# A change to a kernel

A Trainium2 kernel in Tile. Each change is traced through the code before it is run; then its result is given, and at the end why.

## The inputs

From the reference program:

~~~python
D_MODEL = 1024
BATCH = 1
SEQ = 1024
DEPTH = 1
CHUNK = 64
D_POOL = D_MODEL // 2
POOL_WINDOWS = (2, 4, 8, 16)
POOL_GROUPS = len(POOL_WINDOWS)
POOL_GC = D_POOL // POOL_GROUPS
D_MLSTM = D_MODEL // 2
N_HEADS = 4
HEAD_DIM = D_MLSTM // N_HEADS
CONV_K = 4
N_GROUPS = 4
EXPERTS_PER_GROUP = 8
N_EXPERTS = N_GROUPS * EXPERTS_PER_GROUP
TOP_K = 2
D_EXPERT = D_MODEL // 2
MOE_BLOCK = 128
EPS = 1e-6
SPLIT_SIZES = (D_POOL, D_MLSTM, D_MLSTM, D_MLSTM, D_MLSTM, N_HEADS, N_HEADS, D_MODEL, D_MODEL)
N_IN = sum(SPLIT_SIZES)
kernel_name = "hybrid_pool_mlstm_hmoe_block"
_drawn_inputs = setup_inputs
def setup_inputs(seed: int = 0) -> dict:
    key = jax.random.key(seed)
    ks = jax.random.split(key, 24)
    nrm = jax.random.normal
    f32 = jnp.float32
    x = nrm(ks[0], (BATCH, SEQ, D_MODEL), f32)
    g_mix = 1.0 + 0.1 * nrm(ks[1], (DEPTH, D_MODEL), f32)
    w_in = nrm(ks[2], (DEPTH, D_MODEL, N_IN), f32) * D_MODEL ** -0.5
    b_i = 0.1 * nrm(ks[3], (DEPTH, N_HEADS), f32)
    b_f = jnp.linspace(3.0, 6.0, N_HEADS, dtype=f32)[None] + 0.1 * nrm(ks[4], (DEPTH, N_HEADS), f32)
    b_if = jnp.concatenate([b_i, b_f], axis=-1)
    conv_q = nrm(ks[5], (DEPTH, CONV_K, D_MLSTM), f32) * CONV_K ** -0.5
    conv_k = nrm(ks[6], (DEPTH, CONV_K, D_MLSTM), f32) * CONV_K ** -0.5
    g_head = 1.0 + 0.1 * nrm(ks[7], (DEPTH, D_MLSTM), f32)
    w_pool = nrm(ks[8], (DEPTH, POOL_GROUPS, POOL_GC, POOL_GC), f32) * POOL_GC ** -0.5
    pool_scale = 1.0 + 0.1 * nrm(ks[9], (DEPTH, D_POOL), f32)
    w_br_a = nrm(ks[10], (DEPTH, D_POOL, D_MODEL), f32) * D_POOL ** -0.5
    w_br_b = nrm(ks[11], (DEPTH, D_MLSTM, D_MODEL), f32) * D_MLSTM ** -0.5
    w_out = nrm(ks[12], (DEPTH, D_MODEL, D_MODEL), f32) * D_MODEL ** -0.5
    g_ffn = 1.0 + 0.1 * nrm(ks[13], (DEPTH, D_MODEL), f32)
    w_rg = nrm(ks[14], (DEPTH, D_MODEL, N_GROUPS), f32) * D_MODEL ** -0.5
    b_rg = 0.01 * nrm(ks[15], (DEPTH, N_GROUPS), f32)
    w_re = nrm(ks[16], (DEPTH, D_MODEL, N_EXPERTS), f32) * D_MODEL ** -0.5
    b_re = 0.01 * nrm(ks[17], (DEPTH, N_EXPERTS), f32)
    w_e_gate = nrm(ks[18], (DEPTH, N_EXPERTS, D_MODEL, D_EXPERT), f32) * D_MODEL ** -0.5
    w_e_up = nrm(ks[19], (DEPTH, N_EXPERTS, D_MODEL, D_EXPERT), f32) * D_MODEL ** -0.5
    w_e_down = nrm(ks[20], (DEPTH, N_EXPERTS, D_EXPERT, D_MODEL), f32) * D_EXPERT ** -0.5
    g_final = 1.0 + 0.1 * nrm(ks[21], (D_MODEL,), f32)
    return {"x": x, "g_mix": g_mix, "w_in": w_in, "b_if": b_if, "conv_q": conv_q,
            "conv_k": conv_k, "g_head": g_head, "w_pool": w_pool, "pool_scale": pool_scale,
            "w_br_a": w_br_a, "w_br_b": w_br_b, "w_out": w_out, "g_ffn": g_ffn,
            "w_rg": w_rg, "b_rg": b_rg, "w_re": w_re, "b_re": b_re, "w_e_gate": w_e_gate,
            "w_e_up": w_e_up, "w_e_down": w_e_down, "g_final": g_final}
def setup_inputs(seed=0):
    import zlib
    import numpy as np
    out = dict(_drawn_inputs(seed))
    spreads = {}
    factors = {'b_rg': 42.114, 'b_re': 6.237}
    for name, (base, spread) in spreads.items():
        noise = np.random.default_rng([zlib.crc32(name.encode()), seed]).standard_normal(out[name].shape)
        drawn = base * np.exp(spread * noise) if base else spread * noise
        out[name] = __import__('jax').numpy.asarray(drawn.astype(out[name].dtype))
    for name, factor in factors.items():
        out[name] = (out[name] * factor).astype(out[name].dtype)
    return out
~~~

## The kernel

This version passes the check below. Parts that the changes do not touch are left out, as marked.

~~~python
from contextlib import ExitStack
import concourse.bass as bass
import concourse.tile as tile
from concourse import mybir
from concourse.bass import ds
from concourse.masks import make_identity
from concourse._compat import with_exitstack
F32 = mybir.dt.float32
F32R = mybir.dt.float32r
BF = mybir.dt.bfloat16
I32 = mybir.dt.int32
U32 = mybir.dt.uint32
AF = mybir.ActivationFunctionType
OP = mybir.AluOpType
AX = mybir.AxisListType
P = 128
S = 1024
D = 1024
KT = D // P
TT = S // P
HS = 512
TH = HS // P
DP = 512
H = 4
DH = 128
NE = 32
NG = 4
EG = 8
FE = 512
# ... lines 30 to 34 left out
def kernel_body(
    ctx: ExitStack, tc: tile.TileContext,
    x, g_mix, w_in, b_if, conv_q, conv_k, g_head, w_pool, pool_scale, w_br_a, w_br_b, w_out,
    g_ffn, w_rg, b_rg, w_re, b_re, w_gate, w_up, w_down, g_final, out, dbg=None,
):
    nc = tc.nc
    dbg = dbg or (lambda name, ap: None)
    PSUM = bass.MemoryType.PSUM
    xf = x.rearrange("b s d -> (b s) d")
    of = out.rearrange("b s d -> (b s) d")
    w_in = w_in[0]
    w_br_a, w_br_b, w_out = w_br_a[0], w_br_b[0], w_out[0]
    w_gate, w_up, w_down = w_gate[0], w_up[0], w_down[0]
    cp = ctx.enter_context(tc.tile_pool(name="cp", bufs=1))
    dram = ctx.enter_context(tc.tile_pool(name="dram", bufs=1, space=bass.MemoryType.DRAM))
    xtd = dram.tile([S, D], F32, name="xtd")
    x1d = dram.tile([S, D], F32, name="x1d")
    yd = dram.tile([2 * S, D], F32, name="yd")
    def bcast(row, n):
        return bass.AP(tensor=row.tensor, offset=row.offset, ap=[[0, P], [1, n]])
    identf = cp.tile([P, P], F32, name="identf")
    iotaf = cp.tile([P, P], F32, name="iotaf")
    pcol = cp.tile([P, 1], F32, name="pcol")
    gates = cp.tile([P, TT, 2], F32, name="gates")
# ... lines 59 to 61 left out
    dst = cp.tile([P, NE], I32, name="dst")
    nov_i = cp.tile([1, 1], I32, name="nov_i")
    etab = cp.tile([P, 16], F32, name="etab")
    btab = cp.tile([P, 16], F32, name="btab")
    etab_i = cp.tile([1, 16], I32, name="etab_i")
    dn = ctx.enter_context(ExitStack())
    cd = dn.enter_context(tc.tile_pool(name="cd", bufs=1))
# ... lines 69 to 79 stand in the diff
        return pp.tile(shape, F32, name=name, tag="acc", bufs=4)
    def mps(shape, name):
        return pp.tile(shape, F32, name=name, tag="mps", bufs=4)
    xr = [t4([P, D], F32, f"xr{t}") for t in range(2)]
    gmixb = cd.tile([P, D], F32, name="gmixb", tag="gb", bufs=2)
    nc.sync.dma_start(xr[0], xf[0:P])
# ... lines 86 to 95 stand in the diff
    iota_i = t2([P, P], I32, "iota_i")
# ... lines 97 to 106 stand in the diff
        nc.vector.tensor_copy(identb, identf)
        nc.vector.tensor_scalar(maskn, jp, 0.0, NEG, op0=OP.is_lt, op1=OP.mult)
        nc.vector.tensor_scalar(ustrict, jp, 0.0, None, op0=OP.is_gt)
        nc.vector.tensor_copy(iotaf, iota_i)
        nc.vector.tensor_copy(pcol, pcol_i)
        for n, sr in ((0, conv_q), (1, conv_k)):
            nc.sync.dma_start(chv[16 * n:16 * n + 16], sr[0].rearrange("j (c p) -> (j c) p", p=P))
        nc.sync.dma_start(chv[32:36], pool_scale[0].rearrange("(c p) -> c p", p=P))
        nc.sync.dma_start(chv[36:44], g_ffn[0].rearrange("(c p) -> c p", p=P))
        nc.sync.dma_start(gheadb, bcast(g_head[0], DP))
        tpc = mps([P, 44], "tpc")
        nc.tensor.transpose(tpc, chv, identf[0:44, 0:44])
        nc.vector.tensor_scalar(chn[:, 0:32], tpc[:, 0:32], 0.5, None, op0=OP.mult)
        nc.vector.tensor_copy(chn[:, 32:44], tpc[:, 32:44])
        nc.sync.dma_start(wpl_r, w_pool[0].rearrange("g c d -> c g d"))
        split(wpl_h, wpl_l, wpl_r)
# ... lines 123 to 140 stand in the diff
    nc.gpsimd.memset(enc, 0.0)
    tp1 = cd.tile([P, TT], F32, name="tp1")
    for t in range(TT):
        nc.gpsimd.memset(tp1[:, t:t + 1], float(t + 1))
# ... lines 145 to 151 stand in the diff
        ti = sm.tile(shape, I32, name=pool_name + "i", tag="ni" + str(shape[1]))
        if fast:
            nc.scalar.activation(y, v, AF.Sqrt)
            nc.vector.reciprocal(y, y)
        else:
            nc.vector.tensor_single_scalar(ti, v.bitcast(I32), 1, op=OP.logical_shift_right)
            nc.vector.tensor_scalar(y.bitcast(I32), ti, -1, 0x5F3759DF, op0=OP.mult, op1=OP.add)
        n = 1 if fast else 3
        for it in range(n):
            nc.vector.tensor_tensor(a, y, y, op=OP.mult)
            nc.vector.scalar_tensor_tensor(a, a, -0.5, v, op0=OP.mult, op1=OP.mult)
            nc.vector.scalar_tensor_tensor(out_ap if it == n - 1 else y, a, 1.5, y, op0=OP.add, op1=OP.mult)
    def split(hi, lo, src):
        nc.scalar.activation(hi, src, AF.Copy)
        nc.vector.tensor_tensor(lo, src, hi.bitcast(F32), op=OP.subtract)
# ... lines 167 to 181 stand in the diff
        nc.tensor.matmul(o, al, bh, start=False, stop=last)
    st = {}
    man = ctx.enter_context(ExitStack())
    man.enter_context(tc.manual_schedule(engines={mybir.EngineType.PE}))
    def p0(hf, t):
# ... lines 187 to 201 left out
        ss = sm.tile([P, 1], F32, name=f"ss{g}", tag="ss")
        nc.scalar.activation(xn, xt, AF.Square, accum_out=ss)
        rs = sm.tile([P, 1], F32, name=f"rs{g}", tag="rs")
# ... lines 205 to 207 left out
        for i in range(2):
            tp = mps([P, 4, P], f"htp{g}{i}")
            for k in range(4):
                kk = 4 * i + k
                nc.tensor.transpose(tp[:, k, :], xn[:, kk * P:(kk + 1) * P], identf)
            split(st["hh", hf][i][:, :, t * P:(t + 1) * P], st["hl", hf][i][:, :, t * P:(t + 1) * P], tp)
    def zT(hf, o, piece):
        wh, wl = piece
        hh, hl = st["hh", hf], st["hl", hf]
# ... lines 217 to 226 stand in the diff
            split(ifh[:, :, 32 * a:32 * a + 4], ifl[:, :, 32 * a:32 * a + 4], raw[:, :, 4 * a:4 * a + 4])
        ifp = acc([P, HS], f"ifp{hf}")
        zT(hf, ifp, (ifh, ifl))
        i_s = t2([H, HS], F32, f"i_s{hf}")
        f_s = t2([H, HS], F32, f"f_s{hf}")
        nc.scalar.activation(i_s, ifp[0:H], AF.Identity, bias=bi[:, 0:1])
        nc.scalar.activation(f_s, ifp[32:32 + H], AF.Identity, bias=bi[:, 1:2])
# ... lines 234 to 237 left out
        nc.vector.scalar_tensor_tensor(f_s, f_s, 0.0, e_s, op0=OP.min, op1=OP.subtract)
        b_s = t2([H, HS], F32, f"b_s{hf}")
        for c in range(TH):
            cs = slice(c * P, (c + 1) * P)
# ... lines 242 to 251 stand in the diff
        for c in range(TH):
            cs = slice(c * P, (c + 1) * P)
            mp_ = mprev if c == 0 else m_s[:, c * P - 1:c * P]
            nc.vector.tensor_scalar(rows[32:32 + H, cs], r_s[:, cs], mp_, None, op0=OP.add)
            nc.vector.tensor_scalar(rows[96:96 + H, cs], rows[0:H, cs], r_s[:, (c + 1) * P - 1:(c + 1) * P],
                                    None, op0=OP.add)
        nc.vector.tensor_copy(mprev, m_s[:, HS - 1:HS])
        st["rows"], st["r"] = rows, r_s
    def u_cols(hf):
        rows = st["rows"]
# ... lines 262 to 281 stand in the diff
        if n == 0 and h == 0:
            st["qk"] = [blk([P, H, HS], F32, f"q{hf}"), blk([P, H, HS], F32, f"k{hf}")]
        o = acc([P, HS], f"z{hf}{n}{h}")
        zT(hf, o, wcol(w_in, C_Q + (n * H + h) * P, KT, f"wq{hf}{n}{h}"))
        zt = t2([P, HS + 3], F32, f"zt{hf}{n}{h}")
        zi = n * H + h
        nc.gpsimd.tensor_copy(zt[:, 0:3], zhist[:, zi, :])
# ... lines 289 to 300 left out
    def u_vo(hf, n, ch):
# ... lines 302 to 308 left out
        hh, hl = st["hh", hf], st["hl", hf]
        c0 = C_V if n == 0 else C_O
        o = [acc([P, 2, 256], f"vo{hf}{n}{ch}{i}") for i in range(2)]
        for kh in range(2):
            wh, wl = wpiece(
# ... lines 314 to 333 left out
        cs = slice(c * P, (c + 1) * P)
# ... lines 335 to 357 left out
            nc.vector.tensor_tensor(kw, ktp, st["wst"][:, c, :][:, :, None].to_broadcast([P, H, P]), op=OP.mult)
            st["kw", c] = kw
    def ml_b(hf, c):
        g = hf * TH + c
        cs = slice(c * P, (c + 1) * P)
        qT, kT = st["qk"]
        v1, wint, dec, pm = st["v1"], st["wint"], st["dec"], st["pm", c]
        C_prev = st.get("C")
        nm = m2([P, H, 130], f"nm{g}")
        for h2 in range(2):
# ... lines 368 to 379 left out
            if g:
                nc.vector.tensor_tensor(nm[:, hs2, 0:129], nm[:, hs2, 0:129], itp[:, :, 0:129], op=OP.add)
            else:
# ... lines 383 to 389 stand in the diff
                    h = 2 * h2 + i
                    nc.tensor.matmul(cps[:, i, 0:129], kw[:, h, :], v1[:, c, h, 0:129], start=True, stop=True)
                for i in range(2):
                    h = 2 * h2 + i
                    if g:
                        nc.vector.scalar_tensor_tensor(C_new[:, h, 0:129], C_prev[:, h, 0:129], dec[:, c, h:h + 1],
                                                       cps[:, i, 0:129], op0=OP.mult, op1=OP.add)
# ... lines 397 to 418 stand in the diff
        for h in range(H):
            nc.vector.tensor_scalar(hm[:, h, :], nm[:, h, 0:P], mv[:, h, 0:1], sc[:, h:h + 1],
                                    op0=OP.subtract, op1=OP.mult)
        nc.vector.tensor_tensor(hm, hm, st["go"][:, c, :].rearrange("p (h e) -> p h e", e=P), op=OP.mult)
        st["hm", c] = hm
    def ml_c(hf, c):
        g = hf * TH + c
        cs = slice(c * P, (c + 1) * P)
# ... lines 427 to 465 left out
        wh, wl = piece
# ... lines 467 to 470 left out
    def u_ga(hf, c):
# ... lines 472 to 479 left out
        yo = acc([P, HS], f"ya{hf}{c}")
        branch(yo, st["bp"], c % 2, st["plh"], st["pll"])
        nc.vector.scalar_tensor_tensor(st["ma", c // 4][:, c % 4, :], th, 1.0, yo, op0=OP.add, op1=OP.mult)
    def u_gb(hf, c):
# ... lines 484 to 492 left out
        yo = acc([P, HS], f"yb{hf}{c}")
        branch(yo, st["bp"], c % 2, st["hmh"], st["hml"])
        mt = t2([P, HS], F32, f"mt{hf}{c}")
        nc.vector.scalar_tensor_tensor(mt, th, 1.0, yo, op0=OP.add, op1=OP.mult)
        nc.vector.tensor_tensor(mt, mt, st["ma", c // 4][:, c % 4, :], op=OP.add)
        split(st["mgh", c // 4][:, c % 4, :], st["mgl", c // 4][:, c % 4, :], mt)
    def p4_start(hf):
        st["gffn"] = cd.tile([P, D], F32, name=f"gffnb{hf}", tag="gb", bufs=2)
# ... lines 501 to 508 left out
        st["x1"] = [x1p[t // 2][:, t % 2, :] for t in range(TH)]
        for t in range(TH):
            g = hf * TH + t
            nc.sync.dma_start(st["x1"][t], xf[g * P:(g + 1) * P])
        st["ssq"] = sm.tile([P, TH, 2], F32, name=f"ssq{hf}", tag="ssq", bufs=1)
    def finish(hf, t, ch, o):
        g = hf * TH + t
# ... lines 516 to 522 stand in the diff
    def rt_tr(hf, t, k2):
        g = hf * TH + t
        if k2 == 0:
            st["xT", t] = t4([P, KT, P], F32, f"xqT{g}")
        tp = mps([P, 4, P], f"xtp{g}{k2}")
        for k in range(4):
            nc.tensor.transpose(tp[:, k, :], st["x1"][t][:, (4 * k2 + k) * P:(4 * k2 + k + 1) * P], identf)
# ... lines 530 to 537 left out
    def wo_stream(ch, kk):
        if kk == 0:
            st["oo"] = [acc([P, 512], f"wo0{ch}{t}") for t in range(TH)]
        wh, wl = wpiece(wo_src(ch, kk), [2, 512], f"wo{ch}{kk}")
# ... lines 542 to 550 left out
    def wo_load(ch):
        woh = [blk([P, 4, 512], F32R, f"woh{ch}{i}") for i in range(2)]
        wol = [blk([P, 4, 512], F32R, f"wol{ch}{i}") for i in range(2)]
        for kk in range(4):
            rw = wp.tile([P, 2, 512], F32, name=f"wor{ch}{kk}", tag="raw", bufs=3)
# ... lines 556 to 575 left out
        rs = sm.tile([P, TH], F32, name=f"frs{hf}", tag="frs", bufs=1)
# ... lines 577 to 613 left out
    def rt_rank(hf):
        hg = slice(hf * TH, hf * TH + TH)
        rs, lg, g8, e8, ef, eh, both = st["rt"]
# ... lines 617 to 631 left out
        if hf == 0:
            for t in range(TH):
                nc.vector.tensor_tensor(prevsum, prevsum, both[:, t, :], op=OP.add)
    def rt_xq(hf):
        rs = st["rt"][0]
# ... lines 637 to 643 stand in the diff
        rs, lg, g8, e8, ef, eh, both = st["rt"]
        ng = sm.tile([P, TH, 4], F32, name=f"ng{hf}", tag="ng", bufs=1)
        ge = sm.tile([P, TH, NG], F32, name=f"ge{hf}", tag="ge", bufs=1)
        nc.vector.tensor_tensor(ge, lg[:, :, 4:8], b3(g8[:, :, 0:1], [P, TH, NG]), op=OP.subtract)
        nc.scalar.activation(ge, ge, AF.Exp)
        nc.vector.reduce_sum(ng[:, :, 0:1], ge, axis=AX.X)
        nc.vector.tensor_tensor(ng[:, :, 1:2], e8[:, :, 1:2], e8[:, :, 0:1], op=OP.subtract)
        nc.scalar.activation(ng[:, :, 1:2], ng[:, :, 1:2], AF.Exp)
        nc.vector.scalar_tensor_tensor(ng[:, :, 0:1], ng[:, :, 1:2], 1.0, ng[:, :, 0:1], op0=OP.add, op1=OP.mult)
        nc.vector.reciprocal(ng[:, :, 0:1], ng[:, :, 0:1])
        nc.vector.tensor_tensor(ng[:, :, 1:2], ng[:, :, 1:2], ng[:, :, 0:1], op=OP.mult)
        nc.vector.tensor_tensor(ng[:, :, 2:3], ng[:, :, 0:1], ng[:, :, 1:2], op=OP.add)
        nc.vector.tensor_tensor(ng[:, :, 3:4], ef[:, :, 0:1], ef[:, :, 1:2], op=OP.is_lt)
        nc.vector.tensor_tensor(ng[:, :, 0:1], ng[:, :, 0:1], ng[:, :, 1:2], op=OP.subtract)
# ... lines 658 to 663 stand in the diff
    for t in range(TH):
        p0(0, t)
    late_consts()
    for hf in range(2):
# ... lines 668 to 709 left out
        if hf == 0:
            for ch in range(2):
                for kk in range(4):
                    wo_stream(ch, kk)
                    if kk % 2:
# ... lines 715 to 723 stand in the diff
                if t:
                    rt_tr(1, t - 1, 1)
# ... lines 726 to 728 left out
            rt_top(1)
            rt_rank(1)
# ... lines 731 to 747 stand in the diff
    idp = mps([P, 3, NE], "idp")
    for n in range(2 * TT):
        nc.tensor.matmul(idp.rearrange("p a e -> p (a e)"), ohr[:, n // 2, n % 2, :],
                         enc[:, n // 2, n % 2, :, :].rearrange("p a e -> p (a e)"),
                         start=n == 0, stop=n == 2 * TT - 1)
    decode(idp, NE, src, dst, sm, "id")
    cnp = mps([P, NE], "cnp")
# ... lines 755 to 800 stand in the diff
            tp = mq.tile([P, 4, P], F32, name=f"tp{e}{k2}", tag="tr", bufs=2)
# ... lines 802 to 931 stand in the diff
def kernel(**inputs):
    import numpy as _np
# ... lines 934 to 939 left out
    for name in _INS:
        a = _np.ascontiguousarray(inputs[name])
        arrays[f"in_{name}_dram"] = a
        args.append(nc.dram_tensor(f"in_{name}_dram", a.shape, _mybir.dt.from_np(a.dtype), kind="ExternalInput").ap())
    for i, (shape, dtype) in enumerate(_OUTS):
        dt = _mybir.dt.from_np(_np.dtype(dtype))
        args.append(nc.dram_tensor(f"out_{i}_dram", shape, dt, kind="ExternalOutput").ap())
# ... lines 947 to 950 left out
~~~

## The check

Each version is built for the chip and then run in the instruction-level simulator with its race detector on. The run must end, and the outputs must be finite and agree with the reference within bounds. A version can fail by a data race, a semaphore race, a deadlock, NaN or inf, wrong values, a read of memory that it has not written, or a refusal by the build. The simulator fills memory that was never written with NaN and refuses most reads of bytes that still belong to an earlier tile. Tile gives a tile its slot at its first write; tiles of one tag take their slots in the order in which the code first writes them, while other ready work may be reordered; a deadlock over slots is found when the kernel is built.

## Change 1, to the kernel above

~~~diff
--- before.py
+++ after.py
@@ -69,11 +69,13 @@
     b8 = dn.enter_context(tc.tile_pool(name="b8", bufs=12))
     wp = dn.enter_context(tc.tile_pool(name="wp", bufs=2))
     sm = dn.enter_context(tc.tile_pool(name="sm", bufs=2))
+    phs = ctx.enter_context(ExitStack())
+    ph = phs.enter_context(tc.tile_pool(name="ph", bufs=1, side="right"))
     pp = dn.enter_context(tc.tile_pool(name="pp", bufs=1, space=PSUM))
     def blk(shape, dt, name):
         return b8.tile(shape, dt, name=name, tag="b8")
     def t2(shape, dt, name):
-        return sm.tile(shape, dt, name=name, tag="t2", bufs=6)
+        return ph.tile(shape, dt, name=name, tag="t2", bufs=6)
     def t4(shape, dt, name):
         return sm.tile(shape, dt, name=name, tag="t4", bufs=4)
     def acc(shape, name):
@@ -86,10 +88,10 @@
     nc.sync.dma_start(gmixb, bcast(g_mix[0], D))
     nc.sync.dma_start(xr[1], xf[P:2 * P])
     make_identity(nc, identf)
-    identb = cd.tile([P, P], BF, name="identb")
+    identb = ph.tile([P, P], BF, name="identb")
     jp = t2([P, P], I32, "jp")
     nc.gpsimd.iota(jp, pattern=[[1, P]], base=0, channel_multiplier=-1)
-    maskn = cd.tile([P, P], BF, name="maskn")
+    maskn = ph.tile([P, P], BF, name="maskn")
     ustrict = cd.tile([P, P], BF, name="ustrict")
     onesb = cd.tile([P, P], BF, name="onesb")
     nc.gpsimd.memset(onesb, 1.0)
@@ -97,10 +99,10 @@
     nc.gpsimd.iota(iota_i, pattern=[[1, P]], base=0, channel_multiplier=0)
     pcol_i = cd.tile([P, 1], I32, name="pcol_i")
     nc.gpsimd.iota(pcol_i, pattern=[[0, 1]], base=0, channel_multiplier=1)
-    gheadb = cd.tile([P, DP], F32, name="gheadb")
+    gheadb = ph.tile([P, DP], F32, name="gheadb")
     chn = cd.tile([P, 44], F32, name="chn")
-    chv = cd.tile([44, P], F32, name="chv")
-    bi = cd.tile([H, 2], F32, name="bi")
+    chv = ph.tile([44, P], F32, name="chv")
+    bi = ph.tile([H, 2], F32, name="bi")
     wr = cd.tile([P, KT, NG + NE], F32, name="wr")
     brb = cd.tile([P, NG + NE], F32, name="brb")
     def late_consts():
@@ -123,18 +125,18 @@
         nc.vector.tensor_scalar(gheadb, gheadb, 0.5, None, op0=OP.mult)
     for n in range(2):
         nc.sync.dma_start(bi[:, n:n + 1], b_if[0, n * H:(n + 1) * H].rearrange("(h o) -> h o", o=1))
-    rcnt = cd.tile([P, 4, 16], F32, name="rcnt")
+    rcnt = ph.tile([P, 4, 16], F32, name="rcnt")
     def late_consts2():
         for g in range(4):
             nc.vector.tensor_scalar(rcnt[:, g, :], iotaf[:, 0:16], 1.0, float(2 ** (g + 1)), op0=OP.add, op1=OP.min)
         nc.vector.reciprocal(rcnt, rcnt)
-    rst = cd.tile([H, P], F32, name="rst")
+    rst = ph.tile([H, P], F32, name="rst")
     nc.vector.memset(rst, 1.0)
-    zhist = cd.tile([P, 8, 3], F32, name="zhist")
+    zhist = ph.tile([P, 8, 3], F32, name="zhist")
     nc.gpsimd.memset(zhist, 0.0)
-    uhist = cd.tile([P, 4, 16], F32, name="uhist")
+    uhist = ph.tile([P, 4, 16], F32, name="uhist")
     nc.gpsimd.memset(uhist, 0.0)
-    mprev = cd.tile([H, 1], F32, name="mprev")
+    mprev = ph.tile([H, 1], F32, name="mprev")
     nc.gpsimd.memset(mprev, 0.0)
     ohr = cd.tile([P, TT, 2, P], BF, name="ohr")
     enc = cd.tile([P, TT, 2, 3, NE], BF, name="enc")
@@ -145,7 +147,7 @@
     prevsum = cd.tile([P, NE], BF, name="prevsum")
     nc.gpsimd.memset(prevsum, 0.0)
     def m2(shape, name):
-        return sm.tile(shape, F32, name=name, tag="m2", bufs=5)
+        return ph.tile(shape, F32, name=name, tag="m2", bufs=5)
     def rsqrt(out_ap, v, shape, pool_name, fast=False):
         y = sm.tile(shape, F32, name=pool_name + "y", tag="ny" + str(shape[1]))
         a = sm.tile(shape, F32, name=pool_name + "a", tag="na" + str(shape[1]))
@@ -167,15 +169,15 @@
     def wpiece(src, shape, name):
         raw = wp.tile([P] + shape, F32, name=name + "r", tag="raw", bufs=3)
         nc.sync.dma_start(raw, src)
-        hi = wp.tile([P] + shape, F32R, name=name + "h", tag="whi", bufs=2)
-        lo = wp.tile([P] + shape, F32R, name=name + "l", tag="wlo", bufs=2)
+        hi = ph.tile([P] + shape, F32R, name=name + "h", tag="whi", bufs=2)
+        lo = ph.tile([P] + shape, F32R, name=name + "l", tag="wlo", bufs=2)
         split(hi, lo, raw)
         return hi, lo
     def wcol(w, c0, nk, name):
         return wpiece(w.rearrange("(k p) c -> p k c", p=P)[:, :, c0:c0 + P], [nk, P], name)
-    wpl_r = sm.tile([P, 4, P], F32, name="wplr", tag="t2", bufs=6)
-    wpl_h = cd.tile([P, 4, P], F32R, name="wpl_h")
-    wpl_l = cd.tile([P, 4, P], F32R, name="wpl_l")
+    wpl_r = t2([P, 4, P], F32, "wplr")
+    wpl_h = ph.tile([P, 4, P], F32R, name="wpl_h")
+    wpl_l = ph.tile([P, 4, P], F32R, name="wpl_l")
     def mm3(o, ah, al, bh, bl, first, last):
         nc.tensor.matmul(o, ah, bh, start=first, stop=False)
         nc.tensor.matmul(o, ah, bl, start=False, stop=False)
@@ -217,10 +219,10 @@
         for k in range(KT):
             mm3(o, wh[:, k, :], wl[:, k, :], hh[k // 4][:, k % 4, :], hl[k // 4][:, k % 4, :], k == 0, k == KT - 1)
     def u_if(hf):
-        raw = wp.tile([P, KT, 8], F32, name=f"ifr{hf}", tag="ifr", bufs=1)
+        raw = ph.tile([P, KT, 8], F32, name=f"ifr{hf}", tag="ifr", bufs=1)
         nc.sync.dma_start(raw, w_in.rearrange("(k p) c -> p k c", p=P)[:, :, C_I:C_I + 8])
-        ifh = wp.tile([P, KT, P], F32R, name=f"ifh{hf}", tag="whi", bufs=2)
-        ifl = wp.tile([P, KT, P], F32R, name=f"ifl{hf}", tag="wlo", bufs=2)
+        ifh = ph.tile([P, KT, P], F32R, name=f"ifh{hf}", tag="whi", bufs=2)
+        ifl = ph.tile([P, KT, P], F32R, name=f"ifl{hf}", tag="wlo", bufs=2)
         nc.gpsimd.memset(ifh.bitcast(F32), 0.0)
         nc.gpsimd.memset(ifl.bitcast(F32), 0.0)
         for a in range(2):
@@ -242,10 +244,10 @@
             nc.vector.tensor_tensor_scan(b_s[:, cs], rst, f_s[:, cs], 0.0, op0=OP.mult, op1=OP.add)
         m_s = t2([H, HS], F32, f"m_s{hf}")
         nc.vector.tensor_tensor_scan(m_s, f_s, i_s, mprev, op0=OP.add, op1=OP.max)
-        rows = cd.tile([P, HS], F32, name=f"rows{hf}", tag="rows")
+        rows = ph.tile([P, HS], F32, name=f"rows{hf}", tag="rows")
         if hf == 0:
             nc.gpsimd.memset(rows, 0.0)
-        r_s = cd.tile([H, HS], F32, name=f"r_s{hf}", tag="r_s")
+        r_s = ph.tile([H, HS], F32, name=f"r_s{hf}", tag="r_s")
         nc.vector.tensor_sub(rows[0:H], i_s, b_s)
         nc.vector.tensor_sub(r_s, b_s, m_s)
         nc.vector.tensor_scalar(rows[64:64 + H], m_s, -1.0, None, op0=OP.mult)
@@ -262,20 +264,20 @@
         ctp = mps([P, TH, P], f"ctp{hf}")
         for c in range(TH):
             nc.tensor.transpose(ctp[:, c, :], rows[:, c * P:(c + 1) * P], identf)
-        acol = cd.tile([P, TH, H], F32, name=f"acol{hf}", tag="acol")
+        acol = ph.tile([P, TH, H], F32, name=f"acol{hf}", tag="acol")
         nc.vector.tensor_copy(acol, ctp[:, :, 0:H])
-        ecol = cd.tile([P, TH, 68], F32, name=f"ecol{hf}", tag="ecol")
+        ecol = ph.tile([P, TH, 68], F32, name=f"ecol{hf}", tag="ecol")
         nc.scalar.activation(ecol, ctp[:, :, 32:100], AF.Exp)
-        wst = cd.tile([P, TH, H], F32, name=f"wst{hf}", tag="wst")
+        wst = ph.tile([P, TH, H], F32, name=f"wst{hf}", tag="wst")
         nc.vector.tensor_scalar(wst, ecol[:, :, 64:68], DH ** -0.5, None, op0=OP.mult)
-        wint = cd.tile([P, TH, H], F32, name=f"wint{hf}", tag="wint")
+        wint = ph.tile([P, TH, H], F32, name=f"wint{hf}", tag="wint")
         nc.vector.tensor_copy(wint, ecol[:, :, 0:H])
         st["acol"], st["ecol"], st["wst"], st["wint"] = acol, ecol, wst, wint
     def u_dec(hf):
         decp = mps([P, TH * H], f"decp{hf}")
         nc.tensor.matmul(decp, identf[:, P - 1:P].to_broadcast([P, P]), st["wint"].rearrange("p c h -> p (c h)"),
                          start=True, stop=True)
-        dec = cd.tile([P, TH, H], F32, name=f"dec{hf}", tag="dec")
+        dec = ph.tile([P, TH, H], F32, name=f"dec{hf}", tag="dec")
         nc.vector.tensor_copy(dec.rearrange("p c h -> p (c h)"), decp)
         st["dec"] = dec
     def u_qk(hf, n, h):
@@ -383,7 +385,7 @@
                 nc.vector.tensor_copy(nm[:, hs2, 0:129], itp[:, :, 0:129])
         if g < TT - 1:
             kw = st["kw", c]
-            C_new = sm.tile([P, H, 130], F32, name=f"C{g}", tag="C")
+            C_new = ph.tile([P, H, 130], F32, name=f"C{g}", tag="C", bufs=2)
             for h2 in range(2):
                 cps = mps([P, 2, 256], f"cps{g}{h2}")
                 for i in range(2):
@@ -397,22 +399,22 @@
                     else:
                         nc.vector.tensor_copy(C_new[:, h, 0:129], cps[:, i, 0:129])
             st["C"] = C_new
-        sb = sm.tile([P, H, 6], F32, name=f"st{g}", tag="st")
-        mv = sm.tile([P, H, 2], F32, name=f"mv{g}", tag="mv")
+        sb = ph.tile([P, H, 6], F32, name=f"st{g}", tag="st", bufs=2)
+        mv = ph.tile([P, H, 2], F32, name=f"mv{g}", tag="mv", bufs=2)
         for h in range(H):
             nc.vector.bn_stats(sb[:, h, :], nm[:, h, 0:P])
         for h in range(H):
             nc.vector.bn_aggr(mv[:, h, :], sb[:, h, :])
         nq = nm[:, :, P:P + 1]
-        den = sm.tile([P, H, 1], F32, name=f"den{g}", tag="den")
+        den = ph.tile([P, H, 1], F32, name=f"den{g}", tag="den", bufs=2)
         nc.vector.scalar_tensor_tensor(den, nq, -1.0, nq, op0=OP.mult, op1=OP.max)
         nc.vector.tensor_tensor(den, den, st["ecol"][:, c, 32:36][:, :, None], op=OP.max)
         nc.vector.reciprocal(den, den)
-        vr = sm.tile([P, H], F32, name=f"vr{g}", tag="vr")
+        vr = ph.tile([P, H], F32, name=f"vr{g}", tag="vr", bufs=2)
         nc.vector.tensor_tensor(vr, mv[:, :, 1], den[:, :, 0], op=OP.mult)
         nc.vector.tensor_tensor(vr, vr, den[:, :, 0], op=OP.mult)
         nc.vector.tensor_scalar(vr, vr, EPS, None, op0=OP.add)
-        sc = sm.tile([P, H], F32, name=f"sc{g}", tag="sc")
+        sc = ph.tile([P, H], F32, name=f"sc{g}", tag="sc", bufs=2)
         rsqrt(sc, vr, [P, H], f"l{g}")
         nc.vector.tensor_tensor(sc, sc, den[:, :, 0], op=OP.mult)
         hm = m2([P, H, P], f"hm{g}")
@@ -516,7 +518,7 @@
         x1 = st["x1"][t]
         xs = x1[:, ch * 512:(ch + 1) * 512]
         nc.vector.scalar_tensor_tensor(xs, o, 0.5, xs, op0=OP.mult, op1=OP.add)
-        sq = t2([P, 512], F32, f"fsq{g}{ch}")
+        sq = sm.tile([P, 512], BF, name=f"fsq{g}{ch}", tag="fsq")
         nc.scalar.activation(sq, xs, AF.Square, accum_out=st["ssq"][:, t, ch:ch + 1])
         if ch == 1:
             nc.sync.dma_start(x1d[g * P:(g + 1) * P], x1)
@@ -637,7 +639,11 @@
         for t in range(TH):
             g = hf * TH + t
             xq = t4([P, D], F32, f"xq{g}")
-            nc.vector.scalar_tensor_tensor(xq, st["x1"][t], rs[:, t:t + 1], st["gffn"], op0=OP.mult, op1=OP.mult)
+            for c in range(2):
+                cs = slice(c * 512, (c + 1) * 512)
+                nc.vector.scalar_tensor_tensor(
+                    xq[:, cs].rearrange("p (k q) -> p k q", k=4), st["x1"][t][:, cs].rearrange("p (q k) -> p k q", k=4),
+                    rs[:, t:t + 1], st["gffn"][:, cs].rearrange("p (q k) -> p k q", k=4), op0=OP.mult, op1=OP.mult)
             nc.sync.dma_start(xtd[g * P:(g + 1) * P], xq)
     def rt_gate(hf):
         hg = slice(hf * TH, hf * TH + TH)
@@ -658,6 +664,22 @@
         nc.vector.tensor_tensor(ng[:, :, 0:1], ng[:, :, 0:1], ng[:, :, 3:4], op=OP.mult)
         nc.vector.tensor_tensor(gates[:, hg, 0:1], ng[:, :, 0:1], ng[:, :, 1:2], op=OP.add)
         nc.vector.tensor_tensor(gates[:, hg, 1:2], ng[:, :, 2:3], gates[:, hg, 0:1], op=OP.subtract)
+    R1, R2 = 7, 8
+    raws, pieces = {}, {}
+    def rawslot(n, shape, name):
+        if n % (R1 + R2) < R1:
+            return r1.tile(shape, F32, name=name, tag="raw", bufs=R1)
+        return mp.tile(shape, F32, name=name, tag="raw", bufs=R2)
+    def load(n):
+        e, c = divmod(n, 6)
+        if c < 4:
+            w = w_gate if c < 2 else w_up
+            srcap = w[e, (c % 2) * 512:(c % 2) * 512 + 512, :].rearrange("(p k) f -> p k f", k=4)
+            raws[n] = rawslot(n, [P, 4, FE], f"rw{n}")
+        else:
+            srcap = w_down[e, (c - 4) * 256:(c - 4) * 256 + 256, :].rearrange("(p k) f -> p k f", k=2)
+            raws[n] = rawslot(n, [P, 2, D], f"rw{n}")
+        nc.sync.dma_start(raws[n], srcap)
     def run(*calls):
         for c in calls:
             c[0](*c[1:])
@@ -715,9 +737,13 @@
                         p0(1, 2 * ch + kk // 2)
         else:
             wo_load(0)
+            phs.close()
+            r1 = ctx.enter_context(tc.tile_pool(name="r1", bufs=1, side="right", reuse_waits="tile"))
             for t in range(TH):
                 wo_tile(0, t)
             wo_load(1)
+            for n in range(R1):
+                load(n)
             for t in range(TH):
                 wo_tile(1, t)
                 rt_tr(1, t, 0)
@@ -731,17 +757,15 @@
             rt_xq(1)
             rt_gate(1)
     both = st["rt"][6]
-    man.close()
     dbg("x1", x1d)
     dbg("eids", eids)
     dbg("ranks", ranks)
     dbg("gates", gates)
     def decode(idp, n, src, dst, pool, name):
-        f = pool.tile([P, 3, n], F32, name=name + "f", tag="idf")
+        f = pool.tile([P, 3, n], F32, name=name + "f", tag="idf", bufs=1)
         nc.vector.tensor_scalar(f[:, 0, :], idp[:, 1, :], 0.0, BIG, op0=OP.is_equal, op1=OP.mult)
         nc.vector.scalar_tensor_tensor(f[:, 1, :], idp[:, 1, :], float(P), f[:, 0, :], op0=OP.mult, op1=OP.add)
-        nc.vector.tensor_tensor(f[:, 1, :], idp[:, 0, :], f[:, 1, :], op=OP.add)
-        nc.vector.tensor_scalar(f[:, 1, :], f[:, 1, :], -float(P), None, op0=OP.add)
+        nc.vector.scalar_tensor_tensor(f[:, 1, :], idp[:, 0, :], -float(P), f[:, 1, :], op0=OP.add, op1=OP.add)
         nc.vector.tensor_copy(src, f[:, 1, :])
         nc.vector.scalar_tensor_tensor(f[:, 2, :], idp[:, 2, :], float(S), f[:, 1, :], op0=OP.mult, op1=OP.add)
         nc.vector.tensor_copy(dst, f[:, 2, :])
@@ -755,46 +779,42 @@
     nc.tensor.matmul(cnp, onesb, prevsum, start=True, stop=False)
     for t in range(TH):
         nc.tensor.matmul(cnp, onesb, both[:, t, :], start=False, stop=t == TH - 1)
-    nbi = sm.tile([P, NE], I32, name="nbi", tag="nbi")
-    nc.vector.tensor_scalar(nbi, cnp, float(P - 1), None, op0=OP.add)
-    nc.vector.tensor_single_scalar(nbi, nbi, 7, op=OP.arith_shift_right)
-    nbf = sm.tile([P, NE], F32, name="nbf", tag="nbf")
-    nc.vector.tensor_scalar(nbf, nbi, -1.0, 0.0, op0=OP.add, op1=OP.max)
-    ones32 = sm.tile([P, NE], F32, name="ones32", tag="ones32")
-    nc.vector.memset(ones32, 1.0)
-    cum = sm.tile([P, NE], F32, name="cum", tag="cum")
-    nc.vector.tensor_tensor_scan(cum, ones32, nbf, 0.0, op0=OP.mult, op1=OP.add)
-    nc.vector.tensor_copy(nov_i, cum[0:1, NE - 1:NE])
-    for n in range(16):
-        le = sm.tile([P, NE], F32, name=f"le{n}", tag="le")
-        nc.vector.tensor_scalar(le, cum, float(n), None, op0=OP.is_le)
-        nc.vector.reduce_sum(etab[:, n:n + 1], le, axis=AX.X)
-        nc.vector.tensor_tensor(le, le, cum, op=OP.mult)
-        nc.vector.reduce_max(btab[:, n:n + 1], le, axis=AX.X)
-    nc.vector.tensor_tensor(btab, iotaf[:, 0:16], btab, op=OP.subtract)
-    nc.vector.tensor_scalar(btab, btab, 1.0, float(P), op0=OP.add, op1=OP.mult)
-    nc.vector.tensor_scalar(etab_i, etab[0:1, :], float(NE - 1), None, op0=OP.min)
+    cnt = cp.tile([P, NE], F32, name="cnt")
+    nc.vector.tensor_copy(cnt, cnp)
     dn.close()
     mo = ctx.enter_context(ExitStack())
     mp = mo.enter_context(tc.tile_pool(name="mp", bufs=1, reuse_waits="tile"))
-    mq = mo.enter_context(tc.tile_pool(name="mq", bufs=1, space=PSUM))
+    mq = mo.enter_context(tc.tile_pool(name="mq", bufs=1, space=PSUM, reuse_waits="tile"))
+    def moe_consts():
+        nbi = mp.tile([P, NE], I32, name="nbi")
+        nc.vector.tensor_scalar(nbi, cnt, float(P - 1), None, op0=OP.add)
+        nc.vector.tensor_single_scalar(nbi, nbi, 7, op=OP.arith_shift_right)
+        nbf = mp.tile([P, NE], F32, name="nbf")
+        nc.vector.tensor_scalar(nbf, nbi, -1.0, 0.0, op0=OP.add, op1=OP.max)
+        ones32 = mp.tile([P, NE], F32, name="ones32")
+        nc.vector.memset(ones32, 1.0)
+        cum = mp.tile([P, NE], F32, name="cum")
+        nc.vector.tensor_tensor_scan(cum, ones32, nbf, 0.0, op0=OP.mult, op1=OP.add)
+        nc.vector.tensor_copy(nov_i, cum[0:1, NE - 1:NE])
+        for n in range(16):
+            le = mp.tile([P, NE], F32, name=f"le{n}", tag="le")
+            nc.vector.tensor_scalar(le, cum, float(n), None, op0=OP.is_le)
+            nc.vector.reduce_sum(etab[:, n:n + 1], le, axis=AX.X)
+            nc.vector.tensor_tensor(le, le, cum, op=OP.mult)
+            nc.vector.reduce_max(btab[:, n:n + 1], le, axis=AX.X)
+        nc.vector.tensor_tensor(btab, iotaf[:, 0:16], btab, op=OP.subtract)
+        nc.vector.tensor_scalar(btab, btab, 1.0, float(P), op0=OP.add, op1=OP.mult)
+        nc.vector.tensor_scalar(etab_i, etab[0:1, :], float(NE - 1), None, op0=OP.min)
     NX = 3
     xgs = [mp.tile([P, D], F32, name=f"xg{n}") for n in range(NX)]
     for n in range(NX):
         nc.gpsimd.memset(xgs[n], 0.0)
-    def mwpiece(srcap, shape, name):
-        raw = mp.tile([P] + shape, F32, name=name + "r", tag="raw", bufs=8)
-        nc.sync.dma_start(raw, srcap)
-        hi = mp.tile([P] + shape, F32R, name=name + "h", tag="whi", bufs=3)
-        lo = mp.tile([P] + shape, F32R, name=name + "l", tag="wlo", bufs=3)
-        split(hi, lo, raw)
-        return hi, lo
-    scat = []
-    for e in range(NE):
-        xg = xgs[e % NX]
-        nc.gpsimd.indirect_dma_start(out=xg, out_offset=None, in_=xtd,
+    def gather(e):
+        nc.gpsimd.indirect_dma_start(out=xgs[e % NX], out_offset=None, in_=xtd,
                                      in_offset=bass.IndirectOffsetOnAxis(ap=src[:, e:e + 1], axis=0),
                                      bounds_check=S - 1, oob_is_err=False)
+    def xtrans(e):
+        xg = xgs[e % NX]
         xh = mp.tile([P, KT, P], F32R, name=f"xh{e}", tag="xh", bufs=2)
         xl = mp.tile([P, KT, P], F32R, name=f"xl{e}", tag="xl", bufs=2)
         for k2 in range(2):
@@ -802,130 +822,190 @@
             for k in range(4):
                 nc.tensor.transpose(tp[:, k, :], xg[:, (4 * k2 + k) * P:(4 * k2 + k + 1) * P], identf)
             split(xh[:, 4 * k2:4 * k2 + 4, :], xl[:, 4 * k2:4 * k2 + 4, :], tp)
-        ps = []
-        for n, w in ((0, w_gate), (1, w_up)):
-            o = mq.tile([P, FE], F32, name=f"gu{e}{n}", tag="gu", bufs=4)
-            for c in range(2):
-                wh, wl = mwpiece(w[e, c * 512:(c + 1) * 512, :].rearrange("(k p) f -> p k f", p=P), [4, FE], f"w{e}{n}{c}")
-                for k in range(4):
-                    mm3(o, xh[:, 4 * c + k, :], xl[:, 4 * c + k, :], wh[:, k, :], wl[:, k, :],
-                        c == 0 and k == 0, c == 1 and k == 3)
-            ps.append(o)
+        st["x", e] = (xh, xl)
+    def piece(n, half):
+        if half == 0 and n + R1 + R2 < 6 * NE:
+            load(n + R1 + R2)
+        rw = raws[n]
+        hi = mp.tile([P, 1024], F32R, name=f"wh{n}{half}", tag="whi", bufs=4)
+        lo = mp.tile([P, 1024], F32R, name=f"wl{n}{half}", tag="wlo", bufs=4)
+        sl = rw.rearrange("p k f -> p (k f)")[:, half * 1024:(half + 1) * 1024]
+        split(hi, lo, sl)
+        return hi, lo
+    def gate_up(e, n):
+        xh, xl = st["x", e]
+        o = mq.tile([P, FE], F32, name=f"gu{e}{n}", tag="gu", bufs=4)
+        for c in range(2):
+            for half in range(2):
+                wh, wl = piece(6 * e + 2 * n + c, half)
+                for k in range(2):
+                    kk = 4 * c + 2 * half + k
+                    fs = slice(k * FE, (k + 1) * FE)
+                    mm3(o, xh[:, kk, :], xl[:, kk, :], wh[:, fs], wl[:, fs], kk == 0, kk == KT - 1)
+        return o
+    def glu(e, og, ou):
         hd = mp.tile([P, FE], F32, name=f"hd{e}", tag="hd", bufs=2)
-        nc.scalar.activation(hd, ps[0], AF.Silu)
-        nc.vector.tensor_tensor(hd, hd, ps[1], op=OP.mult)
+        nc.scalar.activation(hd, og, AF.Silu)
+        hp = mp.tile([P, 2, 2, P], F32, name=f"hp{e}", tag="hp", bufs=2)
+        nc.vector.tensor_tensor(hp, hd.rearrange("p (c q k) -> p c k q", c=2, k=2),
+                                ou.rearrange("p (c q k) -> p c k q", c=2, k=2), op=OP.mult)
+        st["hp", e] = hp
+    def htrans(e):
+        hp = st["hp", e]
         tp = mq.tile([P, 4, P], F32, name=f"th{e}", tag="tr", bufs=2)
         for k in range(4):
-            nc.tensor.transpose(tp[:, k, :], hd[:, k * P:(k + 1) * P], identf)
+            nc.tensor.transpose(tp[:, k, :], hp[:, k // 2, k % 2, :], identf)
         hh = mp.tile([P, 4, P], F32R, name=f"hh{e}", tag="hh", bufs=2)
         hl = mp.tile([P, 4, P], F32R, name=f"hl{e}", tag="hl", bufs=2)
         split(hh, hl, tp)
+        st["h", e] = (hh, hl)
+    scat = []
+    def down(e):
+        hh, hl = st["h", e]
         yo = [mq.tile([P, 512], F32, name=f"y{e}{n}", tag="yo", bufs=2) for n in range(2)]
         for c in range(2):
-            wh, wl = mwpiece(w_down[e, c * 256:(c + 1) * 256, :].rearrange("(k p) f -> p k f", p=P), [2, D], f"wd{e}{c}")
             for k in range(2):
+                kk = 2 * c + k
+                wh, wl = piece(6 * e + 4 + c, k)
                 for n in range(2):
                     ns = slice(n * 512, (n + 1) * 512)
-                    mm3(yo[n], hh[:, 2 * c + k, :], hl[:, 2 * c + k, :], wh[:, k, ns], wl[:, k, ns],
-                        c == 0 and k == 0, c == 1 and k == 1)
+                    mm3(yo[n], hh[:, kk, :], hl[:, kk, :], wh[:, ns], wl[:, ns], kk == 0, kk == 3)
         ys = mp.tile([P, D], F32, name=f"ys{e}", tag="ys", bufs=2)
-        nc.scalar.activation(ys[:, 0:512], yo[0], AF.Copy)
-        nc.vector.tensor_copy(ys[:, 512:D], yo[1])
+        for n in range(2):
+            nc.scalar.activation(ys[:, n * 512:(n + 1) * 512], yo[n], AF.Copy)
+        return ys
+    def scatter(e, ys):
         sc = nc.gpsimd.indirect_dma_start(out=yd, out_offset=bass.IndirectOffsetOnAxis(ap=dst[:, e:e + 1], axis=0),
                                           in_=ys, in_offset=None, bounds_check=2 * S - 1, oob_is_err=False)
         for o_ in scat:
             tc.declare_no_dep(sc.ins, o_.ins, reason="rows of other slots")
         scat.append(sc)
-    mo.close()
-    ov = ctx.enter_context(ExitStack())
-    op_ = ov.enter_context(tc.tile_pool(name="ovp", bufs=1))
-    oq = ov.enter_context(tc.tile_pool(name="ovq", bufs=1, space=PSUM))
+        return sc
+    for n in range(R1, R1 + R2):
+        load(n)
+    gather(0)
+    gather(1)
+    xtrans(0)
+    zs, ylo, lo_reads = [], [], []
+    for e in range(NE):
+        if e + 2 < NE:
+            gather(e + 2)
+        if e == NE - 2:
+            gfb = rawslot(6 * NE + 2 * TH, [P, D], "gfb")
+            nc.sync.dma_start(gfb, bcast(g_final, D))
+            for t in range(TH):
+                z = rawslot(6 * NE + t, [P, 2, D], f"z{t}")
+                nc.sync.dma_start(z, x1d[2 * t * P:(2 * t + 2) * P].rearrange("(a p) d -> p a d", p=P))
+                zs.append(z)
+        if e == NE - 1:
+            for t in range(TH):
+                yl = rawslot(6 * NE + TH + t, [P, 2, D], f"yl{t}")
+                lo_reads.append(nc.sync.dma_start(yl, yd[2 * t * P:(2 * t + 2) * P].rearrange("(a p) d -> p a d", p=P)))
+                ylo.append(yl)
+        og = gate_up(e, 0)
+        ou = gate_up(e, 1)
+        glu(e, og, ou)
+        if e + 1 < NE:
+            xtrans(e + 1)
+        htrans(e)
+        ys = down(e)
+        sc = scatter(e, ys)
+        if e == 0:
+            moe_consts()
+    for r_ in lo_reads:
+        tc.declare_no_dep(sc.ins, r_.ins, reason="the last expert is no token's lower one")
+    man.close()
+    def z_lo(t):
+        for a in range(2):
+            nc.vector.scalar_tensor_tensor(zs[t][:, a, :], ylo[t][:, a, :], gates[:, 2 * t + a, 0:1], zs[t][:, a, :],
+                                           op0=OP.mult, op1=OP.add)
+    for t in range(TH):
+        z_lo(t)
     nov = nc.values_load(nov_i[0:1, 0:1], min_val=0, max_val=16)
     with tc.For_i(0, nov, 1) as it:
-        ebs = op_.tile([P, 2], F32, name="ebs")
+        ebs = mp.tile([P, 2], F32, name="ebs")
         nc.vector.tensor_copy(ebs[:, 0:1], etab[:, ds(it, 1)])
         nc.vector.tensor_copy(ebs[:, 1:2], btab[:, ds(it, 1)])
-        em = op_.tile([P, TT, 2], F32, name="em")
+        em = mp.tile([P, TT, 2], F32, name="em")
         nc.vector.tensor_scalar(em, eids, ebs[:, 0:1], None, op0=OP.is_equal)
-        rk = op_.tile([P, TT, 2], F32, name="rk")
+        rk = mp.tile([P, TT, 2], F32, name="rk")
         nc.vector.tensor_scalar(rk, ranks, ebs[:, 1:2], None, op0=OP.subtract)
-        oidp = oq.tile([P, 3, 1], F32, name="oidp")
+        oidp = mq.tile([P, 3, 1], F32, name="oidp", tag="tr", bufs=2)
         for n in range(2 * TT):
-            oh = op_.tile([P, P], BF, name="oh", bufs=2)
+            oh = mp.tile([P, P], BF, name="oh", bufs=2)
             nc.vector.tensor_scalar(oh, iotaf, rk[:, n // 2, n % 2:n % 2 + 1], None, op0=OP.is_equal)
-            en = op_.tile([P, 3], BF, name="en", bufs=2)
+            en = mp.tile([P, 3], BF, name="en", bufs=2)
             emn = em[:, n // 2, n % 2:n % 2 + 1]
             nc.vector.tensor_tensor(en[:, 0:1], emn, pcol, op=OP.mult)
             nc.vector.tensor_scalar(en[:, 1:2], emn, float(n // 2 + 1), None, op0=OP.mult)
             nc.vector.tensor_scalar(en[:, 2:3], emn, float(n % 2), None, op0=OP.mult)
             nc.tensor.matmul(oidp.rearrange("p a e -> p (a e)"), oh, en, start=n == 0, stop=n == 2 * TT - 1)
-        osrc = op_.tile([P, 1], I32, name="osrc")
-        odst = op_.tile([P, 1], I32, name="odst")
-        decode(oidp, 1, osrc, odst, op_, "oid")
-        xg = op_.tile([P, D], F32, name="oxg")
+        osrc = mp.tile([P, 1], I32, name="osrc")
+        odst = mp.tile([P, 1], I32, name="odst")
+        decode(oidp, 1, osrc, odst, mp, "oid")
+        xg = mp.tile([P, D], F32, name="oxg", tag="ys", bufs=2)
         nc.vector.memset(xg, 0.0)
         nc.gpsimd.indirect_dma_start(out=xg, out_offset=None, in_=xtd,
                                      in_offset=bass.IndirectOffsetOnAxis(ap=osrc[:, 0:1], axis=0),
                                      bounds_check=S - 1, oob_is_err=False)
-        xT = op_.tile([P, KT, P], F32, name="oxT")
+        xT = mp.tile([P, KT, P], F32, name="oxT", tag="xh", bufs=2)
         for k2 in range(2):
-            tp = oq.tile([P, 4, P], F32, name="otp")
+            tp = mq.tile([P, 4, P], F32, name="otp", tag="tr", bufs=2)
             for k in range(4):
                 nc.tensor.transpose(tp[:, k, :], xg[:, (4 * k2 + k) * P:(4 * k2 + k + 1) * P], identf)
             nc.vector.tensor_copy(xT[:, 4 * k2:4 * k2 + 4, :], tp)
         er = nc.sync.value_load(etab_i[0:1, ds(it, 1)], min_val=0, max_val=NE - 1)
         ps = []
         for n, w in ((0, w_gate), (1, w_up)):
-            o = oq.tile([P, FE], F32, name=f"ogu{n}")
+            o = mq.tile([P, FE], F32, name=f"ogu{n}", tag="gu", bufs=4)
             for c in range(2):
-                wt = op_.tile([P, 4, FE], F32, name="owt", bufs=2)
-                nc.sync.dma_start(wt, w[ds(er, 1), c * 512:(c + 1) * 512, :].rearrange("o (k p) f -> p (o k) f", p=P))
+                wt = mp.tile([P, 4, FE], F32, name="owt", tag="raw", bufs=R2)
+                nc.sync.dma_start(wt, w[ds(er, 1), c * 512:(c + 1) * 512, :].rearrange("o (p k) f -> p (o k) f", k=4))
                 for k in range(4):
                     nc.tensor.matmul(o, xT[:, 4 * c + k, :], wt[:, k, :], start=c == 0 and k == 0, stop=c == 1 and k == 3)
             ps.append(o)
-        hd = op_.tile([P, FE], F32, name="ohd")
+        hd = mp.tile([P, FE], F32, name="ohd", tag="hd", bufs=2)
         nc.scalar.activation(hd, ps[0], AF.Silu)
-        nc.vector.tensor_tensor(hd, hd, ps[1], op=OP.mult)
-        tp = oq.tile([P, 4, P], F32, name="otp")
+        hp = mp.tile([P, 2, 2, P], F32, name="ohp", tag="hp", bufs=2)
+        nc.vector.tensor_tensor(hp, hd.rearrange("p (c q k) -> p c k q", c=2, k=2),
+                                ps[1].rearrange("p (c q k) -> p c k q", c=2, k=2), op=OP.mult)
+        tp = mq.tile([P, 4, P], F32, name="otp", tag="tr", bufs=2)
         for k in range(4):
-            nc.tensor.transpose(tp[:, k, :], hd[:, k * P:(k + 1) * P], identf)
-        hT = op_.tile([P, 4, P], F32, name="ohT")
+            nc.tensor.transpose(tp[:, k, :], hp[:, k // 2, k % 2, :], identf)
+        hT = mp.tile([P, 4, P], F32, name="ohT", tag="hh", bufs=2)
         nc.vector.tensor_copy(hT, tp)
-        yo = [oq.tile([P, 512], F32, name=f"oy{n}") for n in range(2)]
+        yo = [mq.tile([P, 512], F32, name=f"oy{n}", tag="yo", bufs=2) for n in range(2)]
         for c in range(2):
-            wt = op_.tile([P, 2, D], F32, name="owd", bufs=2)
-            nc.sync.dma_start(wt, w_down[ds(er, 1), c * 256:(c + 1) * 256, :].rearrange("o (k p) f -> p (o k) f", p=P))
+            wt = mp.tile([P, 2, D], F32, name="owd", tag="raw", bufs=R2)
+            nc.sync.dma_start(wt, w_down[ds(er, 1), c * 256:(c + 1) * 256, :].rearrange("o (p k) f -> p (o k) f", k=2))
             for k in range(2):
                 for n in range(2):
                     nc.tensor.matmul(yo[n], hT[:, 2 * c + k, :], wt[:, k, n * 512:(n + 1) * 512],
                                      start=c == 0 and k == 0, stop=c == 1 and k == 1)
-        ys = op_.tile([P, D], F32, name="oys")
+        ys = mp.tile([P, D], F32, name="oys", tag="ys", bufs=2)
         for n in range(2):
             nc.vector.tensor_copy(ys[:, n * 512:(n + 1) * 512], yo[n])
         nc.gpsimd.indirect_dma_start(out=yd, out_offset=bass.IndirectOffsetOnAxis(ap=odst[:, 0:1], axis=0),
                                      in_=ys, in_offset=None, bounds_check=2 * S - 1, oob_is_err=False)
-    ov.close()
-    fp = ctx.enter_context(tc.tile_pool(name="fp", bufs=1))
+        for t in range(TH):
+            nc.sync.dma_start(zs[t], x1d[2 * t * P:(2 * t + 2) * P].rearrange("(a p) d -> p a d", p=P))
+            nc.sync.dma_start(ylo[t], yd[2 * t * P:(2 * t + 2) * P].rearrange("(a p) d -> p a d", p=P))
+            z_lo(t)
     sm = ctx.enter_context(tc.tile_pool(name="smf", bufs=3))
-    gfb = fp.tile([P, D], F32, name="gfb")
-    nc.sync.dma_start(gfb, bcast(g_final, D))
+    yhi = ylo
+    for t in range(TH):
+        nc.sync.dma_start(yhi[t], yd[S + 2 * t * P:S + (2 * t + 2) * P].rearrange("(a p) d -> p a d", p=P))
     for g in range(TT):
-        rs_ = slice(g * P, (g + 1) * P)
-        xa = fp.tile([P, D], F32, name=f"fx{g}", tag="fx", bufs=3)
-        nc.sync.dma_start(xa, x1d[rs_])
-        for j in range(2):
-            yj = fp.tile([P, D], F32, name=f"fy{g}{j}", tag=f"fy{j}", bufs=3)
-            nc.sync.dma_start(yj, yd[j * S + g * P:j * S + (g + 1) * P])
-            nc.vector.scalar_tensor_tensor(xa, yj, gates[:, g, j:j + 1], xa, op0=OP.mult, op1=OP.add)
-        sq = fp.tile([P, D], F32, name=f"fq{g}", tag="fq", bufs=2)
+        xa = zs[g // 2][:, g % 2, :]
+        yj = yhi[g // 2][:, g % 2, :]
+        nc.vector.scalar_tensor_tensor(xa, yj, gates[:, g, 1:2], xa, op0=OP.mult, op1=OP.add)
         ss = sm.tile([P, 1], F32, name=f"os{g}", tag="ss")
-        nc.scalar.activation(sq, xa, AF.Square, accum_out=ss)
+        nc.scalar.activation(yj, xa, AF.Square, accum_out=ss)
         nc.vector.tensor_scalar(ss, ss, 1.0 / D, EPS, op0=OP.mult, op1=OP.add)
         rs = sm.tile([P, 1], F32, name=f"ors{g}", tag="rs")
-        rsqrt(rs, ss, [P, 1], f"on{g}")
-        ot = fp.tile([P, D], F32, name=f"ot{g}", tag="ot", bufs=3)
-        nc.vector.scalar_tensor_tensor(ot, xa, rs, gfb, op0=OP.mult, op1=OP.mult)
-        nc.sync.dma_start(of[rs_], ot)
+        rsqrt(rs, ss, [P, 1], f"on{g}", fast=True)
+        nc.vector.scalar_tensor_tensor(yj, xa, rs, gfb, op0=OP.mult, op1=OP.mult)
+        nc.sync.dma_start(of[g * P:(g + 1) * P], yj)
 _INS = ['x', 'g_mix', 'w_in', 'b_if', 'conv_q', 'conv_k', 'g_head', 'w_pool', 'pool_scale', 'w_br_a', 'w_br_b',
         'w_out', 'g_ffn', 'w_rg', 'b_rg', 'w_re', 'b_re', 'w_e_gate', 'w_e_up', 'w_e_down', 'g_final']
 _OUTS = [((1, 1024, 1024), 'float32')]
~~~

### Trace

1. Hunks, in order.
- New right-side pool `ph` takes `t2`, `m2`, the dense `whi`/`wlo` and the mLSTM tiles. Former `sm` tags get an explicit `bufs=2`.
- `finish`: `sq` becomes bf16, tag `fsq` in `sm`.
- `rt_xq`: columns of `xq` are permuted per 512-block.
- `rawslot`/`load`: a 15-slot weight ring, 7 in `r1` and 8 in `mp`, rows read as `(p k)`.
- `phs.close()`, `r1` opened, `load(0..6)`.
- `man.close()` moves past the expert loop; `decode` fuses two ops.
- `cnt` added in `cp`; the overflow tables move to `moe_consts`.
- The expert loop is pipelined. `gfb`, `z`, `yl` take ring slots, and `yl` reads `yd[0:S]` at `e == 31`.
- The overflow loop shares the tags of `mp`/`mq` and reloads `zs`, `ylo`.
- The tail reuses `ylo` as `yhi`, with fast `rsqrt`.

2. Do the layouts match? `xq[c*512+k*128+q] = x1[c*512+4q+k]`, with `gffn` viewed alike. Transpose block `4c+k`, partition q, holds feature `c*512+4q+k`. The weight view `(p k) f, k=4` puts row `c*512+4p+k` at `[p,k]`. In `gate_up`, half 1 with k=0 is raw k=2 and `kk = 4c+2`, so they agree. `hp[c,k,q] = hd[c*256+2q+k]`, and `w_down` with `k=2` gives row `c*256+2p+k`. `piece(6e+4+c, k)` cuts 1024 columns, one k. The overflow loop uses the same two views. Layouts agree.

3. `decode`: `(idp0 - 128) + f1` equals the old two steps. It has one PSUM input, which is legal. For token 130, idp0=2 and idp1=2 give 2−128+256=130.

4. Is `ph` used after `phs.close()`? The printed later code uses `wp` (`raw`), `blk`, `sm`, `cd`, `t4`. The bodies of `wo_tile`, `rt_top` and `rt_rank` are left out.

5. Can the ring deadlock? `piece(0,0)` issues `load(15)`; 15%15=0, so it goes to `r1`, whose 7 slots hold 0..6. It waits on the sync queue for `raws[0]`, which both splits free on ScalarE and VectorE without any later load. Middle trip: n=97 (97%15=7, `mp`) loads 112 (7, `mp`). The last load comes from n=176 and is 191.
At e=30, `r1` holds 180..186 and `mp` holds 187..191 with 3 slots free. `gfb` (200%15=5, `r1`) follows the release of 180. `z0..z2` (12, 13, 14) fill `mp`. `z3` (0) follows 181, and `yl0..3` (1..4) follow 182..185. All weights are already issued ahead of these waits, so no cycle forms. In the overflow loop `mp` has 8−3=5 `raw` slots for tiles that are freed one by one.

6. PSUM: `tr` 2 + `gu` 4 + `yo` 2 = 8 banks. `oidp` is freed by `decode` before the second `otp` needs its slot. PE order per trip is gate, up, `xtrans(e+1)`, `htrans(e)`, `down`. In the expert loop each `tr` tile is freed by a `split` that needs its own transposes and no later PE work. `gather(e+2)` rewrites the buffer last read by `xtrans(e-1)`, a tracked tile.

7. SBUF in the expert phase, bytes per partition.
- `r1`: 7×8192 = 57344.
- `mp` large tiles: raw 65536, `xg` 12288, `whi`+`wlo` 32768, `xh`+`xl` 16384, `hd`+`hp` 8192, `hh`+`hl` 8192, `ys` 8192 = 151552. Together with `r1`: 208896.
- `cp` is about 1856, taking the three unprinted tiles as 64+64+128.
- Small `mp` tiles come to 640+832 = 1472, and `smf` to 15×32 = 480.
- Total about 212704. The Trainium skill, page "SBUF — State Buffer", gives about 208 KiB usable. It fits by some 100 bytes if small tiles pad to 32 bytes.

8. Does scatter 31 race with `lo_reads`? `gates[:,:,0]` equals `(p1-p2)*is_lt(ef0,ef1) + p2`, the weight of the lower expert id, so slot 0 is the lower expert. `dst = idp2*S + token`, so expert 31 writes rows ≥1024 only. Empty rows get `BIG` and fall to `bounds_check`. The reads cover rows 0..1023, disjoint from those writes. The lines that fill `enc` are left out.

9. Who writes `yd[0:1024]` before `yl` reads it? Scatters 0..30, which are traced earlier on the same DRAM tile. Each carries 128 rows at most: `ohr` is a one-hot of width P, and `dst[:, e]` has 128 entries. An assignment of rank ≥128 at its expert is written only by the scatter inside `For_i(0, nov, 1)`, where `rk = ranks - btab` and `btab` is a multiple of 128. No line clears `yd`.
The old code read `yd` only after `ov.close()`. The new `nc.sync.dma_start(yl, yd[2*t*P:(2*t+2)*P]...)` for t=0..3 reads all 1024 low rows before that loop. If an expert holds more than 128 tokens, each overflowed token for which it is the lower expert has an unwritten row. The copy into `yl` reads that row before it is written.

10. Is the value repaired? Each loop trip reloads `zs[t]` from `x1d` and `ylo[t]` from `yd` after its scatter, so the last trip sees all rows and the output can end finite. That does not remove the earlier read of unwritten rows, which the check names as a failure. With `nov` ≥ 2 the early trips repeat it.

11. Does overflow occur? The mean load is 2048/32 = 64. `b_rg` is scaled to a spread of 0.42 against group logits of spread near 1, so the favoured group draws roughly 40% of tokens: 1024×0.4×2/8 ≈ 102 per expert. `b_re` (spread 0.06), the weight norms and sampling add some 15%, which puts the fullest of eight experts near or above 128. A larger group bias pushes several over. Unless the full expert is the last of its group, some overflowed tokens likely have it as the lower one. Overflow is likely but cannot be computed by hand.

12. Remaining places. `moe_consts` reads `cnt`, copied from `cnp` before `dn.close()`, and writes `nov_i` before `values_load`. `yhi` overwrites `ylo` after `z_lo` has read it, on tracked tiles, and it reads rows ≥1024 after the loop. `Square` writes into `yj` after the gate term has read it, and the final product overwrites it once `rs` exists. Fast `rsqrt` adds one Newton step to `Sqrt`. The bf16 `sq` is a discarded output, since only `accum_out` is used.

13. Weighing. Layouts, ring slots and banks close. The space total is tight, so a build refusal is a small risk that would come first. The one fault shown by printed lines is the early read of `yd[0:1024]` in step 9. It happens on every schedule once an expert overflows on a token for which it is the lower expert, and the scaled router bias makes that probable. The DMA read of unwritten rows precedes `z_lo`, so it should be met first. A pass needs every low row written by the early read or a simulator that tolerates that read. The forecast is a read of unwritten memory.

Verdict before the run: it reads memory that it has not written, or goes out of bounds (chance of passing: 33 in 100).

### Result

The version passed the check.

## Why change 1 passed

A near version deadlocked:

~~~text
DeadlockException: Deadlock detected!
Tile owt_11999 (needed by I-11830, BassTileLoopBlock from kernel.py::925) is waiting for a slot of tag 'raw' of pool 'r1' (bufs=7); only 6 of that tag's slots are held (by gfb_11487, yl0_11656, yl1_11658, yl2_11660, yl3_11662, z3_11495), but this control-flow block can't start until as many are free as its body uses.
If the tiles on a line above must be live at the same time, raise bufs= for their tag or give some of them another tag.
  line 1027, in kernel: with _tile.TileContext(nc) as tc:
~~~

From that version to this one:

~~~diff
--- before.py
+++ after.py
@@ -960,5 +960,5 @@
             o = mq.tile([P, FE], F32, name=f"ogu{n}", tag="gu", bufs=4)
             for c in range(2):
-                wt = r1.tile([P, 4, FE], F32, name="owt", tag="raw", bufs=R1)
+                wt = mp.tile([P, 4, FE], F32, name="owt", tag="raw", bufs=R2)
                 nc.sync.dma_start(wt, w[ds(er, 1), c * 512:(c + 1) * 512, :].rearrange("o (p k) f -> p (o k) f", k=4))
                 for k in range(4):
@@ -977,5 +977,5 @@
         yo = [mq.tile([P, 512], F32, name=f"oy{n}", tag="yo", bufs=2) for n in range(2)]
         for c in range(2):
-            wt = r1.tile([P, 2, D], F32, name="owd", tag="raw", bufs=R1)
+            wt = mp.tile([P, 2, D], F32, name="owd", tag="raw", bufs=R2)
             nc.sync.dma_start(wt, w_down[ds(er, 1), c * 256:(c + 1) * 256, :].rearrange("o (p k) f -> p (o k) f", k=2))
             for k in range(2):
~~~

The tightest place is the slot count of tag `raw` on entry to `tc.For_i(0, nov, 1)`. `rawslot` sends n to `r1` when `n % (R1 + R2) < R1`. So `z0..z2` (192..194, remainders 12..14) land in `mp`. `z3` (0), `yl0..yl3` (1..4) and `gfb` (200, remainder 5) land in `r1`. All stay live through the loop into the tail, so `r1` has 7−6 = 1 slot free and `mp` has 8−3 = 5.

The rule comes from the near version's message: the block "can't start until as many are free as its body uses". With `r1.tile(..., name="owt", tag="raw", bufs=R1)` the build deadlocked and named those six holders. `mp.tile(..., tag="raw", bufs=R2)` for `owt` and `owd` prevents it. The message gives no needed count. The body makes six such tiles and five free slots sufficed, so the count is likely not the number of tiles. That deadlock gave no program.

No unwritten row from the early `yl` read of `yd[0:S]` reaches the output. With `nov` = 0 the scatters have written every low row. Otherwise each trip reloads `zs[t]` from `x1d` and `ylo[t]` from `yd` before `z_lo(t)`, and the last trip sees all rows. The result does not show which case ran. The chip is not run.

The trace in hindsight. Step 10 was not refuted: "That does not remove the earlier read of unwritten rows, which the check names as a failure." It assumed that a DMA from unwritten `yd` rows is refused. The check states NaN fill for memory never written and refusal for bytes of an earlier tile, and it also names a read of memory that the version has not written as a failure. `yd` is its own DRAM tile, so an unwritten row holds NaN. The reloads `nc.sync.dma_start(zs[t], x1d[...])` and `nc.sync.dma_start(ylo[t], yd[...])`, which step 10 itself noted, come after that read.

If every low row was written, step 10 was never tested and the miss lies in step 11's "Overflow is likely" or in its claim that overflowed tokens have the expert as the lower one. On its own figures, 102 tokens with a spread of 15% put the fullest of eight near 124, and overflow needs 129. Step 13's forecast of a read of unwritten memory was false. `nov` is not shown.

Step 5 counted 8−3 = 5 correctly, but closed on "freed one by one". It missed that the loop needs its slots free on entry. The early read of step 9 stands in the passing version. The sums of step 7 recount correctly.

To carry over. When tiles of a dynamic loop share a tag with tiles that live across the loop, count that tag's free slots at loop entry, pool by pool. When a change reads a DRAM tile before all its rows are written, check whether the inputs can leave a row that it reads unwritten at that point.
